# Expert-loop output path in `moe`: scatter issue, landing waits and `y` slot hand-back on the GpSimd queue

A Trainium2 kernel in raw Bass, reviewed for correctness before it was run.

## The reference

~~~python
import math
import jax, jax.numpy as jnp
from jax import lax
import numpy as np
D_MODEL = 1024
BATCH = 1
SEQ = 512
DEPTH = 1
D_RWKV = D_MODEL
RWKV_HEAD = 64
RWKV_HEADS = D_RWKV // RWKV_HEAD
LORA_W = 64
LORA_A = 64
LORA_G = 128
DECAY_SCALE = math.exp(-0.5)
GN_EPS = 64e-5
D_CONV = D_MODEL
CONV_WIDTH = 31
N_EXPERTS = 64
TOP_K = 8
N_GROUPS = 8
TOPK_GROUPS = 4
D_EXPERT = 256
D_SHARED = 256
ROUTED_SCALE = 2.5
MOE_BLOCK = 1024
N_BRANCH = 2
LN_EPS = 1e-5
RW_SPLITS = (D_RWKV, D_RWKV, D_RWKV, LORA_W, LORA_W, LORA_A, LORA_A, LORA_G)
RW_COLS = sum(RW_SPLITS)
P_TOTAL = RW_COLS + 2 * D_CONV + N_BRANCH * D_MODEL
kernel_name = "hybrid_rwkv7_conformer_moe_encoder"
def layer_norm(x, w=None, b=None, eps=LN_EPS):
    xf = x.astype(jnp.float32)
    mu = jnp.mean(xf, -1, keepdims=True)
    var = jnp.mean(jnp.square(xf - mu), -1, keepdims=True)
    y = (xf - mu) * lax.rsqrt(var + eps)
    if w is not None:
        y = y * w.astype(jnp.float32) + b.astype(jnp.float32)
    return y.astype(x.dtype)
def centred_shift(p, mu_prev, mu_next):
    p_prev = jnp.pad(p, ((0, 0), (1, 0), (0, 0)))[:, :-1]
    p_next = jnp.pad(p, ((0, 0), (0, 1), (0, 0)))[:, 1:]
    return p + mu_prev * (p_prev - p) + mu_next * (p_next - p)
def wkv7_scan(r, w, k, v, kk, a, reverse):
    B, S, H, N = r.shape
    xs = tuple(jnp.swapaxes(t, 0, 1) for t in (r, w, k, v, kk, a))
    def step(state, inp):
        r_t, w_t, k_t, v_t, kk_t, a_t = inp
        s_kk = jnp.einsum('bhvk,bhk->bhv', state, kk_t)
        new = (state * w_t[:, :, None, :]
               - s_kk[..., None] * (kk_t * a_t)[:, :, None, :]
               + v_t[..., None] * k_t[:, :, None, :])
        read = state if reverse else new
        return new, jnp.einsum('bhvk,bhk->bhv', read, r_t)
    _, ys = lax.scan(step, jnp.zeros((B, H, N, N), jnp.float32), xs, reverse=reverse)
    return jnp.swapaxes(ys, 0, 1)
def rwkv7_branch(p_rw, w0, w_up, a0, a_up, g_up, k_k, k_a, r_k, lnx_w, lnx_b):
    B, S, _ = p_rw.shape
    H, N = RWKV_HEADS, RWKV_HEAD
    f32 = jnp.float32
    idx = np.cumsum(RW_SPLITS)[:-1].tolist()
    r, k, v, wl_f, wl_b, al_f, al_b, gl = jnp.split(p_rw.astype(f32), idx, axis=-1)
    heads = lambda t: t.reshape(B, S, H, N)
    g = jax.nn.sigmoid(gl) @ g_up.astype(f32)
    kk = heads(k * k_k.astype(f32))
    kk = kk / jnp.maximum(jnp.linalg.norm(kk, axis=-1, keepdims=True), 1e-12)
    r_h, v_h = heads(r), heads(v)
    outs = []
    ks = []
    for d, (wl, al) in enumerate(((wl_f, al_f), (wl_b, al_b))):
        decay = jnp.exp(-DECAY_SCALE * jax.nn.sigmoid(w0[d].astype(f32) + jnp.tanh(wl) @ w_up[d].astype(f32)))
        a = jax.nn.sigmoid(a0[d].astype(f32) + al @ a_up[d].astype(f32))
        k_d = k * (1.0 + (a - 1.0) * k_a.astype(f32))
        ks.append(k_d)
        outs.append(wkv7_scan(r_h, heads(decay), heads(k_d), v_h, kk, heads(a), reverse=(d == 1)))
    y = outs[0] + outs[1]
    mu = jnp.mean(y, -1, keepdims=True)
    var = jnp.mean(jnp.square(y - mu), -1, keepdims=True)
    y = ((y - mu) * lax.rsqrt(var + GN_EPS)).reshape(B, S, D_RWKV) * lnx_w.astype(f32) + lnx_b.astype(f32)
    bonus = jnp.sum(r_h * heads(ks[0]) * r_k.astype(f32), -1, keepdims=True) * v_h
    return (y + bonus.reshape(B, S, D_RWKV)) * g
def conformer_conv_branch(p_conv, conv_w, conv_b, cnorm_w, cnorm_b, cpw_w, cpw_b):
    h_a, h_b = jnp.split(p_conv, 2, axis=-1)
    h = h_a * jax.nn.sigmoid(h_b)
    pad = CONV_WIDTH // 2
    h = lax.conv_general_dilated(h, conv_w[:, None, :].astype(h.dtype), window_strides=(1,),
                                 padding=[(pad, pad)], dimension_numbers=('NWC', 'WIO', 'NWC'),
                                 feature_group_count=D_CONV) + conv_b
    h = jax.nn.silu(layer_norm(h, cnorm_w, cnorm_b))
    return h @ cpw_w + cpw_b
def token_mix(u, w_in, shift_mu, w0, w_up, a0, a_up, g_up, k_k, k_a, r_k, lnx_w, lnx_b,
              conv_w, conv_b, cnorm_w, cnorm_b, cpw_w, cpw_b, gate_b, w_o):
    proj = u @ w_in
    p_rw, p_conv, p_gate = jnp.split(proj, [RW_COLS, RW_COLS + 2 * D_CONV], axis=-1)
    p_rw = centred_shift(p_rw, shift_mu[0], shift_mu[1])
    y_a = rwkv7_branch(p_rw, w0, w_up, a0, a_up, g_up, k_k, k_a, r_k, lnx_w, lnx_b).astype(u.dtype)
    y_b = conformer_conv_branch(p_conv, conv_w, conv_b, cnorm_w, cnorm_b, cpw_w, cpw_b)
    g_a, g_b = jnp.split(jax.nn.sigmoid(p_gate + gate_b.reshape(-1)), N_BRANCH, axis=-1)
    return (g_a * y_a + g_b * y_b) @ w_o
def moe_ffn(u, router_w, router_b, exp_gate, exp_up, exp_down, sh_gate, sh_up, sh_down):
    B, S, D = u.shape
    T = B * S
    f32 = jnp.float32
    ut = u.reshape(T, D)
    scores = jax.nn.sigmoid(ut.astype(f32) @ router_w.astype(f32))
    sel = scores + router_b.astype(f32)
    grp = sel.reshape(T, N_GROUPS, N_EXPERTS // N_GROUPS)
    grp_score = jnp.sum(lax.top_k(grp, 2)[0], -1)
    _, gidx = lax.top_k(grp_score, TOPK_GROUPS)
    rows = jnp.arange(T)[:, None]
    gmask = jnp.zeros((T, N_GROUPS), bool).at[rows, gidx].set(True)
    emask = jnp.repeat(gmask, N_EXPERTS // N_GROUPS, axis=1)
    _, eidx = lax.top_k(jnp.where(emask, sel, -jnp.inf), TOP_K)
    w_sel = jnp.take_along_axis(scores, eidx, axis=1)
    w_sel = w_sel / jnp.sum(w_sel, -1, keepdims=True) * ROUTED_SCALE
    gate = jnp.zeros((T, N_EXPERTS), f32).at[rows, eidx].set(w_sel)
    blk = math.gcd(T, MOE_BLOCK)
    def expert_block(args):
        ub, gb = args
        h = jax.nn.silu(jnp.einsum('td,edf->tef', ub, exp_gate)) * jnp.einsum('td,edf->tef', ub, exp_up)
        h = h * gb[..., None].astype(h.dtype)
        return jnp.einsum('tef,efd->td', h, exp_down)
    routed = lax.map(expert_block, (ut.reshape(T // blk, blk, D), gate.reshape(T // blk, blk, N_EXPERTS)))
    shared = (jax.nn.silu(ut @ sh_gate) * (ut @ sh_up)) @ sh_down
    return (routed.reshape(T, D).astype(u.dtype) + shared).reshape(B, S, D)
def setup_inputs(seed: int = 0) -> dict:
    key = jax.random.key(seed)
    ks = iter(jax.random.split(key, 48))
    L, D, E, F, Fs = DEPTH, D_MODEL, N_EXPERTS, D_EXPERT, D_SHARED
    beta = (8.0 * DEPTH) ** -0.25
    nrm = lambda shape, s: jax.random.normal(next(ks), shape, jnp.float32) * s
    uni = lambda shape, lo, hi: jax.random.uniform(next(ks), shape, jnp.float32, lo, hi)
    gain = lambda shape: 1.0 + nrm(shape, 0.05)
    return {
        "x": nrm((BATCH, SEQ, D), 1.0),
        "c": nrm((BATCH, D), 1.0),
        "ada_w": nrm((L, D, 6 * D), 0.5 * D ** -0.5),
        "ada_b": nrm((L, 6 * D), 0.02),
        "w_in": nrm((L, D, P_TOTAL), D ** -0.5),
        "shift_mu": uni((L, 2, RW_COLS), 0.0, 0.5),
        "w0": uni((L, 2, D_RWKV), -5.0, 1.0),
        "w_up": nrm((L, 2, LORA_W, D_RWKV), 0.1),
        "a0": nrm((L, 2, D_RWKV), 0.2),
        "a_up": nrm((L, 2, LORA_A, D_RWKV), 0.5 * LORA_A ** -0.5),
        "g_up": nrm((L, LORA_G, D_RWKV), LORA_G ** -0.5),
        "k_k": 0.85 + nrm((L, D_RWKV), 0.05),
        "k_a": gain((L, D_RWKV)),
        "r_k": nrm((L, RWKV_HEADS, RWKV_HEAD), 0.1),
        "lnx_w": gain((L, D_RWKV)),
        "lnx_b": nrm((L, D_RWKV), 0.02),
        "conv_w": nrm((L, CONV_WIDTH, D_CONV), CONV_WIDTH ** -0.5),
        "conv_b": nrm((L, D_CONV), 0.02),
        "cnorm_w": gain((L, D_CONV)),
        "cnorm_b": nrm((L, D_CONV), 0.02),
        "cpw_w": nrm((L, D_CONV, D), beta * D_CONV ** -0.5),
        "cpw_b": nrm((L, D), 0.02),
        "gate_b": nrm((L, N_BRANCH, D), 0.1),
        "w_o": nrm((L, D, D), beta * D ** -0.5),
        "ln1_w": gain((L, D)),
        "ln1_b": nrm((L, D), 0.02),
        "router_w": nrm((L, D, E), D ** -0.5),
        "router_b": nrm((L, E), 0.01),
        "exp_gate": nrm((L, E, D, F), D ** -0.5),
        "exp_up": nrm((L, E, D, F), D ** -0.5),
        "exp_down": nrm((L, E, F, D), beta * F ** -0.5),
        "sh_gate": nrm((L, D, Fs), D ** -0.5),
        "sh_up": nrm((L, D, Fs), D ** -0.5),
        "sh_down": nrm((L, Fs, D), beta * Fs ** -0.5),
        "ln2_w": gain((L, D)),
        "ln2_b": nrm((L, D), 0.02),
    }
def reference(x, c, ada_w, ada_b, w_in, shift_mu, w0, w_up, a0, a_up, g_up, k_k, k_a, r_k,
              lnx_w, lnx_b, conv_w, conv_b, cnorm_w, cnorm_b, cpw_w, cpw_b, gate_b, w_o,
              ln1_w, ln1_b, router_w, router_b, exp_gate, exp_up, exp_down,
              sh_gate, sh_up, sh_down, ln2_w, ln2_b):
    alpha = (2.0 * DEPTH) ** 0.25
    for l in range(DEPTH):
        mod = jax.nn.silu(c) @ ada_w[l] + ada_b[l]
        sh1, sc1, gt1, sh2, sc2, gt2 = jnp.split(mod[:, None, :], 6, axis=-1)
        u1 = layer_norm(x) * (1.0 + sc1) + sh1
        mix = token_mix(u1, w_in[l], shift_mu[l], w0[l], w_up[l], a0[l], a_up[l], g_up[l],
                        k_k[l], k_a[l], r_k[l], lnx_w[l], lnx_b[l], conv_w[l], conv_b[l],
                        cnorm_w[l], cnorm_b[l], cpw_w[l], cpw_b[l], gate_b[l], w_o[l])
        x = layer_norm(alpha * x + (1.0 + gt1) * mix, ln1_w[l], ln1_b[l])
        u2 = layer_norm(x) * (1.0 + sc2) + sh2
        ffn = moe_ffn(u2, router_w[l], router_b[l], exp_gate[l], exp_up[l], exp_down[l],
                      sh_gate[l], sh_up[l], sh_down[l])
        x = layer_norm(alpha * x + (1.0 + gt2) * ffn, ln2_w[l], ln2_b[l])
    return x
_drawn_inputs = setup_inputs
def setup_inputs(seed=0):
    import zlib
    import numpy as np
    out = dict(_drawn_inputs(seed))
    spreads = {}
    factors = {'lnx_b': 2.804, 'conv_b': 2.867, 'cnorm_b': 3.016, 'ln2_b': 2.943, 'cnorm_w': 2.823}
    for name, (base, spread) in spreads.items():
        noise = np.random.default_rng([zlib.crc32(name.encode()), seed]).standard_normal(out[name].shape)
        drawn = base * np.exp(spread * noise) if base else spread * noise
        out[name] = __import__('jax').numpy.asarray(drawn.astype(out[name].dtype))
    for name, factor in factors.items():
        out[name] = (out[name] * factor).astype(out[name].dtype)
    return out
~~~

## The kernel before

This version passed the check below.

Parts that the change does not touch are left out, as marked.

~~~python
from contextlib import ExitStack
import math
import concourse.bass as bass
from concourse import mybir
F32 = mybir.dt.float32
I32 = mybir.dt.int32
F32R = mybir.dt.float32r
ALU = mybir.AluOpType
ACT = mybir.ActivationFunctionType
AX_X = mybir.AxisListType.X
P = 128
T = 512
D = 1024
KC = D // P
TT = T // P
CW = 31
PAD = CW // 2
LN_EPS = 1e-5
RW_COLS = 3 * D + 4 * 64 + 128
MODS = 6
RW_TILES = RW_COLS // P
NPAR = 8
def hold(pool, sem, value, held):
    pool.wait_ge(sem, value)
    pool.sem_inc(held, 1)
class Chain:
    def __init__(self, eng, sem, held=None):
        self.eng, self.sem, self.n, self.trip, self.held = eng, sem, 0, 0, held
    def enter(self, trip, length):
        self.trip, self.length, self.start = trip * length, length, self.n
# ... lines 31 to 36 left out
    def wait(self, but=0):
        if self.held is None:
            self.eng.wait_ge(self.sem, self.trip + self.n - but)
        else:
            hold(self.eng, self.sem, self.trip + self.n, self.held)
    def __call__(self, ins):
        self.mark(ins)
        self.wait()
class Scope:
# ... lines 46 to 51 left out
    def sb(self, name, shape, dt=F32):
        return self.ctx.enter_context(self.nc.sbuf_tensor(f"{self.stage}_{name}", list(shape), dt))
    def ps(self, name, shape=(P, 512)):
        return self.ctx.enter_context(self.nc.psum_tensor(f"{self.stage}_{name}", list(shape), F32))
    def sem(self, name):
        self.sems.append(self.nc.alloc_semaphore(f"{self.stage}_{name}"))
        return self.sems[-1]
HD = 64
C = 64
LEVELS = 6
MASKS = {"mlow": (LEVELS, C), "mup": (LEVELS, C), "mg": (2, 2, C), "eye": (C,), "sum64": (P,), "mean64": (P,), "cmask": (T,)}
def scan_masks(nc, g, ch, mlow, mup, mg):
    sum64, mean64, cmask = (g[n] for n in ("sum64", "mean64", "cmask"))
    def keep(ap, base, pattern, mult, op=ALU.is_ge):
        ch(nc.gpsimd.affine_select(out=ap, in_=ap, compare_op=op, fill=0.0, base=base, pattern=pattern,
                                   channel_multiplier=mult))
    def same_block(ap, b, lo_half=0, half=None):
        size = 2 * b if half is None else b
        keep(ap, -lo_half, [[-2 * b, P // (2 * b)], [0, 2 * b]], 1)
        keep(ap, lo_half + size - 1, [[2 * b, P // (2 * b)], [0, 2 * b]], -1)
    def blocks(ap, b):
        return ap.rearrange("p (n c) -> p n c", c=2 * b)
    ch(nc.gpsimd.memset(mlow[:], 0.0))
    ch(nc.gpsimd.memset(mup[:], 0.0))
# ... lines 76 to 99 left out
N_COLS, N_PAR = 6, 7
def modulation_and_norm(nc, g, x, c, ada_w, ada_b, shift_mu, conv_w, conv_b, cnorm_w, cnorm_b, cpw_b, gate_b,
                        w0, a0, k_k, k_a, r_k, lnx_w, lnx_b, w_in):
    with ExitStack() as ctx:
        s = Scope(nc, ctx, "mod")
        GROUP = 512
        NG = 2 * D // GROUP
# ... lines 107 to 135 left out
        ROW_LOADS = 15
        BIAS_ROW = N_COLS * KC + 2 * RW_TILES
# ... lines 138 to 297 left out
RKV = ("r", "k", "v")
TILES = [(kind, i) for i in range(KC) for kind in ("hb", "ha")] \
# ... lines 300 to 302 left out
N_U = len(TILES)
TILES += [("cpw", n) for n in range(KC)]
RAW, SPLIT, BANKS_P, N_ST = 5, 4, 5, 4
MOD_AFTER = list(range(20, 44, 3))
# ... lines 307 to 326 left out
def projections_and_conv(nc, g, ada_w, ada_b, w_in, cpw_w, w_up, a_up):
    with ExitStack() as ctx:
        s = Scope(nc, ctx, "proj")
        N = len(TILES)
        quota, ends = tap_plan()
        E_CONV = ends[-1]
# ... lines 333 to 336 left out
        QRI, KB = [g["QRI0"], g["QRI1"]], [g["KB0"], g["KB1"]]
# ... lines 338 to 342 left out
        MG = 4 * D // KC
        MC = MG // P
# ... lines 345 to 363 left out
        S = {n: s.sem(n) for n in names}
# ... lines 365 to 428 left out
        def _(pool):
            ch = Chain(pool, S["pchain"])
            def v3(ap):
                return ap.rearrange("p (n c) -> p n c", c=C)
            def decay_and_rate(d):
                pool.wait_ge(S["th"], 2 * d + 2)
# ... lines 435 to 752 left out
NCH = T // C
PAIRS = D // P
JOBS = 2 * PAIRS
DS = math.exp(-0.5)
GN_EPS = 64e-5
NU = 4
BANKS = 5
HEADS = [slice(h * HD, (h + 1) * HD) for h in range(2)]
FILL = {0: {"A0": (("Z", 1),), "C1": (("TV", 0), ("Z", 2)), "B1": (("Z", 3), ("TV", 1)), "A1": (("Z", 4), ("TQ", 0)),
# ... lines 762 to 801 left out
def rwkv(nc, g, w_up, a_up, g_up):
    uses = BankUses().use
    with ExitStack() as ctx:
# ... lines 805 to 818 left out
        GC = g["GC"]
        QRI, KB = [g["QRI0"], g["QRI1"]], [g["KB0"], g["KB1"]]
# ... lines 821 to 826 left out
        W, AC, RP = (s.sb(n, [P, NCH, 2, C]) for n in ("W", "AC", "RP"))
# ... lines 828 to 838 left out
        S = {n: s.sem(n) for n in names}
        in_ready, wst_ready, fin_ready = ([s.sem(f"{n}{i}") for i in range(2)] for n in ("in_ready", "wst_ready", "fin_ready"))
        block = ctx.enter_context(nc.Block())
        def rep(ap, n):
            a = ap.unsqueeze(1)
            return a.broadcast_to([P, n] + list(ap.shape[1:]))
        def flat(ap):
            return ap.rearrange("p a t -> p (a t)")
        def half(X):
            return slice(NU * X, NU * X + NU)
# ... lines 849 to 895 left out
        def _(pool):
            ch = Chain(pool, S["pchain"])
            def v3(ap):
                return ap.rearrange("p (n c) -> p n c", c=C)
            def decay_and_rate(q):
                p, d = divmod(q, 2)
# ... lines 902 to 951 left out
        def _(pe):
# ... lines 953 to 1012 left out
            def values(key):
                _, J, X = key
# ... lines 1015 to 1021 left out
            def base(J, n):
                p, d = divmod(J, 2)
                c = order(d)[n]
                if n < NCH - 1:
                    by_head(sbank[n % 2][:, 0:C], Kts[d][:, c], Vtm[p % 2][:, c], True, False)
                    ins = by_head(sbank[n % 2][:, 0:C], RBs[d][:, c, 2], AC[:, c, 1], False, n == 0)
                    if n == 0:
                        ins.then_inc(S["s_full"], 1)
                y = ybank[:, c * C:(c + 1) * C]
                by_head(y, Vtm[p % 2][:, c], MKs[d][:, c, 1], True, False)
                by_head(y, AC[:, c, 1], RBs[d][:, c, 1], False, n == 0)
            def state(key):
                _, J, n = key
# ... lines 1035 to 1037 left out
                if n < NCH - 1:
                    by_head(sbank[n % 2][:, 0:C], RP[:, c, 1], Sb[:, n % 2], False, True).then_inc(S["s_full"], 1)
                ins = by_head(ybank[:, c * C:(c + 1) * C], Sb[:, n % 2], RP[:, c, 0], False, True)
                if n == NCH - 1:
                    ins.then_inc(S["y_full"], 1)
# ... lines 1043 to 1335 left out
E = 64
F_EXP = 256
GROUPS, PER_GROUP = 8, 8
TOP_GROUPS, TOP_K = 4, 8
ROUTED_SCALE = 2.5
ALPHA = 2.0 ** 0.25
BF16 = mybir.dt.bfloat16
MAX_BLOCKS = (T * TOP_K - E) // P + E
SLOTS = 2
TRIPS = (MAX_BLOCKS - 1) // 2
OVER = MAX_BLOCKS - E + 3
NBT = E + OVER
BIG = 1e30
NO_ROW = 65536
GRP, GCOLS = 3, 4
FIRST_OWN, OWN = 7, 4
ON_PE = 5
def row_of(vec):
    return vec.partition_broadcast(P)
def mix_and_route(nc, g, x, w_o, ln1_w, ln1_b, router_w, router_b, sh_gate, sh_up, sh_down):
    with ExitStack() as ctx:
# ... lines 1357 to 1378 left out
        A = s.sb("A", [P, TT, E])
# ... lines 1380 to 1392 left out
        M = s.sb("M", [E, OVER])
# ... lines 1394 to 1404 left out
        def _(sp):
# ... lines 1406 to 1415 left out
            for t in range(TT):
                sp.wait_ge(u2_ready, t + 1)
                sp.dma_start(g["u2d"][t * P:(t + 1) * P], xs[:, t]).then_inc(u2_out, 16)
            sp.wait_ge(mixed, TT)
            sp.dma_start(g["shd"], sh_down[0].rearrange("(c p) n -> p c n", p=P)).then_inc(shd_in, 16)
# ... lines 1421 to 1454 left out
        def _(pe):
# ... lines 1456 to 1494 left out
            for t in range(TT):
                o = bank[3][:, t * E:(t + 1) * E]
                for i in range(t):
                    nc.tensor.matmul(o, ones[:], A[:, i], start=(i == 0), stop=False)
                nc.tensor.matmul(o, before[:], A[:, t], start=(t == 0), stop=True).then_inc(pos_done, 1)
            shared_up(1, 0)
# ... lines 1501 to 1531 left out
                ch(nc.vector.reciprocal(rstd[:, n:n + 1], rstd[:, n:n + 1]))
                return nc.vector.tensor_scalar(dst, src, mv[:, 0:1], rstd[:, n:n + 1], ALU.subtract, ALU.mult)
            for t in range(TT):
                v.wait_ge(mixed, t + 1)
                for h in range(2):
                    hs_ = slice(h * 512, (h + 1) * 512)
                    nc.vector.tensor_tensor(tmp[:, hs_], bank[2 * t + h][:], rows[:, 0, hs_], ALU.mult).then_inc(mix_read, 1)
                v.wait_ge(mix_read, 2 * t + 2)
                ch(nc.vector.scalar_tensor_tensor(xs[:, t], xs[:, t], ALPHA, tmp[:], ALU.mult, ALU.add))
                ch(norm(xs[:, t], tmp[:], 2 * t))
                ch(nc.vector.tensor_tensor(tmp[:], tmp[:], rows[:, 1], ALU.mult))
                ch(nc.vector.tensor_tensor(g["x1"][:, t], tmp[:], rows[:, 2], ALU.add))
                if t >= 2:
                    v.wait_ge(u2_ready, t - 1)
                norm(g["x1"][:, t], u2n[:, t % 2], 2 * t + 1).then_inc(u2_normed, 1)
            for n in range(2 * TT):
                t, h = n // 2, n % 2
                v.wait_ge(tp_done, n + 1)
                nc.vector.tensor_copy(u2T[:, 4 * h:4 * h + 4, t * P:(t + 1) * P],
                                      bank[n % 2][:].rearrange("p (k t) -> p k t", k=4)).then_inc(tp_read, 1)
            v.wait_ge(rt_in, 32)
            v.wait_ge(consts, 4 + SLOTS)
            for t in range(TT):
                v.wait_ge(score, t + 1)
                ch(nc.vector.tensor_tensor(sel[:, t], sc[:, t], rb[:], ALU.add))
                for q in range(GROUPS):
                    ch.mark(nc.vector.max(m8[:, t, q], sel[:, t, q * PER_GROUP:(q + 1) * PER_GROUP]))
                ch.wait()
                ch(nc.vector.tensor_tensor(gsx[:, t, 4:12], m8[:, t, :, 0], m8[:, t, :, 1], ALU.add))
                ch(nc.vector.max(t8[:, t], gsx[:, t]))
                ch(nc.vector.match_replace(gr[:, t], t8[:, t], gsx[:, t], -BIG))
                ch(nc.vector.tensor_scalar(gr[:, t], gr[:, t], -BIG / 2, -BIG, ALU.is_gt, ALU.mult))
                gv = gr[:, t, 4:12].unsqueeze(2).broadcast_to([P, GROUPS, PER_GROUP])
                ch(nc.vector.tensor_tensor(sel[:, t].rearrange("p (q n) -> p q n", q=GROUPS),
                                           sel[:, t].rearrange("p (q n) -> p q n", q=GROUPS), gv, ALU.add))
                ch(nc.vector.max(t8[:, t], sel[:, t]))
                ch(nc.vector.match_replace(er[:, t], t8[:, t], sel[:, t], -3e38))
                ch(nc.vector.tensor_scalar(A[:, t], er[:, t], -2e38, None, ALU.is_lt))
                v.sem_inc(a_ready, 1)
                ch(nc.vector.tensor_tensor(wgt[:, t], sc[:, t], A[:, t], ALU.mult))
                ch(nc.vector.tensor_reduce(ws[:, t:t + 1], wgt[:, t], AX_X, ALU.add))
                ch(nc.vector.reciprocal(ws[:, t:t + 1], ws[:, t:t + 1]))
                ch.mark(nc.vector.tensor_scalar(wgt[:, t], wgt[:, t], ws[:, t:t + 1], ROUTED_SCALE, ALU.mult, ALU.mult))
                ch.mark(nc.vector.tensor_tensor_scan(rk[:, t], ones[:, 0:E], A[:, t], 0.0, ALU.mult, ALU.add))
            def shared_product(f):
                v.wait_ge(h_done, 2 * f + 2)
                v.wait_ge(sh_silu, f + 1)
                nc.vector.tensor_tensor(hT[:, f], hs[:, f], bank[5 + 2 * f][:], ALU.mult).then_inc(up_read, 1)
            v.wait_ge(mixed, TT)
            shared_product(0)
            v.wait_ge(cnt_done, 1)
            for j in range(3):
                ch.mark(nc.vector.tensor_scalar(cnt[:, j:j + 1], bank[2][0:E, 0:1], float(P * (j + 1)), None, ALU.is_gt))
            ch.wait()
            ch(nc.vector.tensor_reduce(nb[:], cnt[:], AX_X, ALU.add))
            v.sem_inc(nb_ready, 1)
            for t in range(TT):
                v.wait_ge(pos_done, TT)
                nc.vector.scalar_tensor_tensor(g["pos"][:, :, t], bank[3][:, t * E:(t + 1) * E], 1.0, A[:, t],
                                               ALU.add, ALU.mult).then_inc(pos_read, 1)
            def own(c):
                return g["own"][:, :, :, c].rearrange("p e t -> p t e")
            ch.mark(nc.vector.tensor_tensor(own(0), rk[:], A[:], ALU.subtract))
            ch(nc.vector.tensor_copy(own(1), wgt[:]))
            ch(nc.vector.tensor_tensor(rest[:], wgt[:], own(1), ALU.subtract))
            ch(nc.vector.tensor_copy(own(2), rest[:]))
            ch.mark(nc.vector.tensor_tensor(own(3), rest[:], own(2), ALU.subtract))
            ch.mark(nc.vector.memset(g["c0"][:, 0:E], 0.0))
            ch(nc.vector.tensor_copy(g["table"][0:1, 0:E], iob[0:1]))
            v.wait_ge(ci_done, 1)
            ch(nc.vector.tensor_copy(ci[:], bank[0][0:E, 0:1]))
            ch.mark(nc.vector.tensor_scalar(M[:], iob[:, 0:OVER], ci[:], None, ALU.is_ge))
            ch(nc.vector.tensor_scalar(nbr[:], ones[0:E], nb[:], None, ALU.mult))
            v.sem_inc(m_ready, 1)
            shared_product(1)
            v.wait_ge(eb_done, 1)
            ch.mark(nc.vector.tensor_scalar(g["table"][0:1, E:NBT], bank[1][0:1, 0:OVER], float(E - 1), None, ALU.min))
            ch.mark(nc.vector.tensor_scalar(g["table"][0:1, NBT:NBT + 1], bank[1][0:1, P:P + 1], float(E - 1), None, ALU.add))
            ch(nc.vector.tensor_tensor(g["c0"][:, E:NBT], place[:, 0:OVER], bank[1][:, E:E + OVER], ALU.subtract))
            ch(nc.vector.tensor_scalar(g["c0"][:, E:NBT], g["c0"][:, E:NBT], float(P), None, ALU.mult))
def moe(nc, g, exp_gate, exp_up, exp_down, ln2_w, ln2_b):
    with ExitStack() as ctx:
        s = Scope(nc, ctx, "moe")
        raw = [s.sb(f"raw{p}", [P, 2, KC, F_EXP]) for p in range(SLOTS)]
        w_hi = [s.sb(f"w_hi{p}", [P, KC, 2, F_EXP], F32R) for p in range(SLOTS)]
        w_lo = [s.sb(f"w_lo{p}", [P, KC, 2, F_EXP], F32R) for p in range(SLOTS)]
        wd = [s.sb(f"wd{p}", [P, 2, D]) for p in range(SLOTS)]
        xg = [s.sb(f"xg{p}", [P, D]) for p in range(SLOTS)]
        x_hi, x_lo = (s.sb(n, [P, KC, P], F32R) for n in ("x_hi", "x_lo"))
        S_ = s.sb("S", [P, TT, P], BF16)
        pos = s.sb("pos", [P, TT])
        hs, hm = s.sb("hs", [P, F_EXP]), s.sb("hm", [P, F_EXP])
        hT = s.sb("hT", [P, 2, P])
        y = [s.sb(f"y{p}", [P, D]) for p in range(SLOTS)]
        val = s.sb("val", [P, NBT, GRP])
        idx = [s.sb(f"idx{p}", [P, 1], I32) for p in range(SLOTS)]
        sidx = [s.sb(f"sidx{p}", [P, 1], I32) for p in range(SLOTS)]
        pH = s.ps("pH")
        pX = [s.ps(f"pX{h}") for h in range(2)]
        pY = [s.ps(f"pY{h}") for h in range(2)]
        pT, pI = s.ps("pT"), s.ps("pI")
        g_in, u_in, d_in, gathered, scattered, y_free = ([s.sem(f"{n}{p}") for p in range(SLOTS)] for n in (
            "g_in", "u_in", "d_in", "gathered", "scattered", "y_free"))
        (s_built, i_done, i_ready, x_zero, x_turned, x_high, x_split, w_high, w_split, h_done, silu_done, hm_done,
         h_turned, h_read, d_done, y0_read, y1_read, dch, held, rows_in) = (s.sem(n) for n in (
             "s_built i_done i_ready x_zero x_turned x_high x_split w_high w_split h_done silu_done hm_done "
             "h_turned h_read d_done y0_read y1_read dch held rows_in").split())
        block = ctx.enter_context(nc.Block())
        def count(eng):
            return eng.value_load(g["table"][0:1, NBT:NBT + 1], min_val=E - 1, max_val=MAX_BLOCKS - 1)
        def expert(eng, b):
            return bass.ds(eng.value_load(g["table"][0:1, bass.ds(b, 1)], min_val=0, max_val=E - 1), 1)
        def blocks(eng, first, body, last):
            m = count(eng)
            first()
            with eng.Fori(0, TRIPS) as i:
                with eng.If(2 * i + 1 < m):
                    body(2 * i + 1, 1, i)
                    body(2 * i + 2, 0, i + 1)
            half = m // 2
            last(2 * half + 1, half)
            return half + 1
        @block.sync
        def _(sp):
            def load_up(b, p, e):
                sp.dma_start(raw[p][:, 0], exp_gate[0, e].rearrange("a (p k) f -> p (a k) f", p=P)).then_inc(g_in[p], 16)
                sp.dma_start(raw[p][:, 1], exp_up[0, e].rearrange("a (p k) f -> p (a k) f", p=P)).then_inc(u_in[p], 16)
            def load_down(b, p, e):
                sp.dma_start(wd[p][:], exp_down[0, e].rearrange("a (p c) d -> p (a c) d", p=P)).then_inc(d_in[p], 16)
            for b in range(2):
                load_up(b, b, slice(b, b + 1))
                load_down(b, b, slice(b, b + 1))
            for n, vec in enumerate((g["mod"][0][5 * D:6 * D], ln2_w[0], ln2_b[0])):
                sp.dma_start(g["last_rows"][:, n], row_of(vec)).then_inc(rows_in, 16)
            m = count(sp)
            sp.wait_ge(w_split, 4)
            load_up(2, 0, slice(2, 3))
            def body(b, p, after):
                e, following = expert(sp, b), expert(sp, b + 1)
                sp.wait_ge(w_split, 4 * b)
                load_up(b + 1, 1 - p, following)
                sp.wait_ge(d_done, 2 * after)
                load_down(b, p, e)
            with sp.Fori(0, TRIPS) as i:
                with sp.If(2 * i + 1 < m):
                    body(2 * i + 2, 0, 2 * i + 1)
                    body(2 * i + 3, 1, 2 * i + 2)
            sp.wait_ge(rows_in, 48)
        @block.gpsimd
        def _(pool):
            def gather(b, q):
                hold(pool, i_ready, b + 1, held)
                pool.indirect_dma_start(out=xg[q][:], out_offset=None, in_=g["u2d"][:],
                                        in_offset=bass.IndirectOffsetOnAxis(ap=idx[q][:, 0:1], axis=0),
                                        bounds_check=T - 1, oob_is_err=False).then_inc(gathered[q], 16)
            def scatter(b, q, n):
                hold(pool, y0_read, b + 2, held)
                hold(pool, y1_read, b + 2, held)
                pool.indirect_dma_start(out=g["ybuf"][:], out_offset=bass.IndirectOffsetOnAxis(ap=sidx[q][:, 0:1], axis=0),
                                        in_=y[q][:], in_offset=None, bounds_check=T * TOP_K - 1, oob_is_err=False) \
                    .then_inc(scattered[q], 16)
                hold(pool, scattered[q], 16 * (n + 1), held)
                pool.sem_inc(y_free[q], 1)
            for q in range(SLOTS):
                nc.gpsimd.memset(xg[q][:], 0.0).then_inc(x_zero, 1)
            pool.wait_ge(x_zero, SLOTS)
            for q in range(SLOTS):
                gather(q, q)
            hold(pool, x_turned, 2, held)
            gather(2, 0)
            def first():
                hold(pool, x_turned, 4, held)
                gather(3, 1)
            def body(b, p, i):
                hold(pool, x_turned, 2 * b + 4, held)
                gather(b + 3, 1 - p)
                scatter(b - 1, 1 - p, i + (p - 1))
            def last(b, i):
                scatter(b - 1, 0, i)
                scatter(b, 1, i)
            half = blocks(pool, first, body, last)
            pool.wait_ge(gathered[0], 16 * (half + 1))
            pool.wait_ge(gathered[1], 16 * (half + 1))
            pool.wait_ge(g_in[0], 16 * (half + 1))
            pool.wait_ge(u_in[0], 16 * (half + 1))
        @block.tensor
        def _(pe):
            hm3 = hm[:].rearrange("t (p c) -> t c p", c=2)
            def indices(b, q):
                pe.wait_ge(s_built, b + 1)
                for t in range(TT):
                    ins = nc.tensor.matmul(pI[:, 0:GRP * GCOLS], S_[:, t], g["rhs"][:, q, t], start=(t == 0), stop=(t == TT - 1))
                ins.then_inc(i_done, 1)
            def turn_x(b, q, n):
                pe.wait_ge(gathered[q], 16 * (n + 1))
                x3 = xg[q][:].rearrange("t (p k) -> t k p", k=KC)
                for h in range(2):
                    for k in range(4):
                        ins = nc.tensor.transpose(pX[h][:, k * P:(k + 1) * P], x3[:, 4 * h + k], g["ident"][:])
                    ins.then_inc(x_turned, 1)
            def hidden(b, p):
                pe.wait_ge(x_split, 2 * b + 2)
                pe.wait_ge(hm_done, b + 1)
                for k in range(KC):
                    if k % 2 == 0:
                        pe.wait_ge(w_split, 4 * b + k // 2 + 1)
                    for n, (a, w) in enumerate(((x_hi, w_hi), (x_hi, w_lo), (x_lo, w_hi))):
                        ins = nc.tensor.matmul(pH[:], a[:, k], w[p][:, k].rearrange("p w f -> p (w f)"),
                                               start=(k == 0 and n == 0), stop=(k == KC - 1 and n == 2))
                ins.then_inc(h_done, 1)
            def down(b, q, n):
                pe.wait_ge(h_read, b + 1)
                pe.wait_ge(d_in[q], 16 * (n + 1))
                for h, used in ((0, y0_read), (1, y1_read)):
                    pe.wait_ge(used, b + 1)
                    for f in range(2):
                        ins = nc.tensor.matmul(pY[h][:], hT[:, f], wd[q][:, f, h * 512:(h + 1) * 512], start=(f == 0), stop=(f == 1))
                    ins.then_inc(d_done, 1)
            def turn_hidden(b):
                pe.wait_ge(hm_done, b + 2)
                for f in range(2):
                    ins = nc.tensor.transpose(pT[:, f * P:(f + 1) * P], hm3[:, f], g["ident"][:])
                ins.then_inc(h_turned, 1)
            for sem in (hm_done, y0_read, y1_read, *y_free):
                pe.sem_inc(sem, 1)
            for b in range(3):
                if b > 0:
                    pe.wait_ge(i_ready, b)
                indices(b, b % 2)
            turn_x(0, 0, 0)
            def first():
                hidden(0, 0)
                pe.wait_ge(i_ready, 3)
                indices(3, 1)
                turn_x(1, 1, 0)
                turn_hidden(0)
            def body(b, p, i):
                hidden(b, p)
                pe.wait_ge(i_ready, b + 3)
                indices(b + 3, 1 - p)
                turn_x(b + 1, 1 - p, i + p)
                down(b - 1, 1 - p, i + (p - 1))
                turn_hidden(b)
            def last(b, i):
                hidden(b, 1)
                down(b - 1, 0, i)
                turn_hidden(b)
                down(b, 1, i)
            blocks(pe, first, body, last)
        @block.scalar
        def _(act):
            def high(b, p, n):
                act.wait_ge(g_in[p], 16 * (n + 1))
                act.wait_ge(u_in[p], 16 * (n + 1))
                for c in range(4):
                    ks = slice(2 * c, 2 * c + 2)
                    nc.scalar.activation(w_hi[p][:, ks].rearrange("p k w f -> p w k f"), raw[p][:, :, ks], ACT.Copy) \
                       .then_inc(w_high, 1)
            def read_x(b):
                for h in range(2):
                    act.wait_ge(x_turned, 2 * b + h + 1)
                    nc.scalar.activation(x_hi[:, 4 * h:4 * h + 4], pX[h][:].rearrange("p (k t) -> p k t", k=4), ACT.Copy) \
                       .then_inc(x_high, 1)
            def silu(b):
                act.wait_ge(h_done, b + 1)
                nc.scalar.activation(hs[:], pH[:, 0:F_EXP], ACT.Silu).then_inc(silu_done, 1)
            def read_hidden(b):
                act.wait_ge(h_turned, b + 1)
                nc.scalar.activation(hT[:], pT[:, 0:2 * P].rearrange("p (f t) -> p f t", f=2), ACT.Copy).then_inc(h_read, 1)
            def read_y(b, q, n):
                act.wait_ge(d_done, 2 * b + 1)
                act.wait_ge(i_ready, b + 1)
                act.wait_ge(y_free[q], n + 1)
                nc.scalar.activation(y[q][:, 0:512], pY[0][:], ACT.Copy, scale=val[:, bass.ds(b, 1), 2]).then_inc(y0_read, 1)
            high(0, 0, 0)
            read_x(0)
            def first():
                high(1, 1, 0)
                silu(0)
                read_x(1)
                read_hidden(0)
            def body(b, p, i):
                high(b + 1, 1 - p, i + p)
                silu(b)
                read_x(b + 1)
                read_y(b - 1, 1 - p, i + (p - 1))
                read_hidden(b)
            def last(b, i):
                silu(b)
                read_y(b - 1, 0, i)
                read_hidden(b)
                read_y(b, 1, i)
            blocks(act, first, body, last)
        @block.vector
        def _(v):
            ch = Chain(v, dch)
            def match(b, q):
                e = expert(v, b)
                ch.mark(nc.vector.tensor_copy(g["rhs"][:, q, :, FIRST_OWN:FIRST_OWN + OWN], g["own"][:, e].rearrange("p a t c -> p (a t) c")))
                ch(nc.vector.tensor_scalar(pos[:], g["pos"][:, e].rearrange("p a t -> p (a t)"),
                                           g["c0"][:, bass.ds(b, 1)], None, ALU.subtract))
                for t in range(TT):
                    ins = nc.vector.tensor_scalar(S_[:, t], g["place"][:], pos[:, t:t + 1], None, ALU.is_equal)
                    if t < TT - 1:
                        ch.mark(ins)
                ch.wait()
                ins.then_inc(s_built, 1)
            def rows(b, q):
                v.wait_ge(i_done, b + 1)
                ch(nc.vector.tensor_reduce(val[:, bass.ds(b, 1)].rearrange("p a c -> p (a c)"), pI[:, 0:GRP * GCOLS].rearrange("p (a c) -> p a c", a=GRP), AX_X, ALU.add))
                nc.vector.tensor_scalar(idx[q][:], val[:, bass.ds(b, 1), 0], float(NO_ROW), None, ALU.add).then_inc(i_ready, 1)
            def low(b, p):
                for c in range(4):
                    ks = slice(2 * c, 2 * c + 2)
                    v.wait_ge(w_high, 4 * b + c + 1)
                    nc.vector.tensor_tensor(w_lo[p][:, ks].rearrange("p k w f -> p w k f"), raw[p][:, :, ks],
                                            w_hi[p][:, ks].rearrange("p k w f -> p w k f").bitcast(F32), ALU.subtract) \
                      .then_inc(w_split, 1)
            def x_low(b):
                for h in range(2):
                    v.wait_ge(x_high, 2 * b + h + 1)
                    nc.vector.tensor_tensor(x_lo[:, 4 * h:4 * h + 4], pX[h][:].rearrange("p (k t) -> p k t", k=4),
                                            x_hi[:, 4 * h:4 * h + 4].bitcast(F32), ALU.subtract).then_inc(x_split, 1)
            def product(b):
                v.wait_ge(silu_done, b + 1)
                nc.vector.tensor_tensor(hm[:], hs[:], pH[:, F_EXP:2 * F_EXP], ALU.mult).then_inc(hm_done, 1)
            def read_y(b, q, n):
                v.wait_ge(y_free[q], n + 1)
                v.wait_ge(d_done, 2 * b + 2)
                ch.mark(nc.vector.tensor_scalar(sidx[q][:], val[:, bass.ds(b, 1), 1], float(NO_ROW), None, ALU.add))
                nc.vector.tensor_scalar(y[q][:, 512:D], pY[1][:], val[:, bass.ds(b, 1), 2], None, ALU.mult).then_inc(y1_read, 1)
            for b in range(2):
                match(b, b)
                rows(b, b)
            match(2, 0)
            low(0, 0)
            x_low(0)
            rows(2, 0)
            def first():
                match(3, 1)
                low(1, 1)
                product(0)
                x_low(1)
                rows(3, 1)
            def body(b, p, i):
                ch.enter(b - 1, 7)
                match(b + 3, 1 - p)
                low(b + 1, 1 - p)
                product(b)
                x_low(b + 1)
                rows(b + 3, 1 - p)
                read_y(b - 1, 1 - p, i + (p - 1))
                assert ch.n - ch.start == ch.length, ch.n - ch.start
                ch.n = ch.start
            def last(b, i):
                ch.enter(b - 1, 7)
                product(b)
                read_y(b - 1, 0, i)
                read_y(b, 1, i)
                v.wait_ge(y1_read, b + 2)
            blocks(v, first, body, last)
            v.wait_ge(rows_in, 48)
            nc.vector.tensor_scalar(g["last_rows"][:, 0], g["last_rows"][:, 0], 1.0, None, ALU.add)
def last_norm(nc, g, out):
    with ExitStack() as ctx:
        s = Scope(nc, ctx, "last")
        rows = g["last_rows"]
        yb = s.sb("yb", [P, TT, TOP_K, D])
        acc = s.sb("acc", [P, TT, D])
        st = s.sb("st", [P, TT, 2, 6])
        mv = s.sb("mv", [P, TT, 2])
        rstd, shift = s.sb("rstd", [P, TT]), s.sb("shift", [P, TT])
        bank = [s.ps(f"bank{i}") for i in range(8)]
        (normed, scaled, last_ready, var_done, std_done, ready, out_ready, stored, dve, summed, paired) = (s.sem(n) for n in (
            "normed scaled last_ready var_done std_done ready out_ready stored dve summed paired").split())
        yb_in = [s.sem(f"yb_in{n}") for n in range(2 * TT)]
        block = ctx.enter_context(nc.Block())
        @block.sync
        def _(sp):
# ... lines 1911 to 1922 left out
        def _(pe):
            for t in range(TT):
                for h in range(2):
                    for f in range(2):
                        nc.tensor.matmul(bank[2 * t + h][:], g["u1T"][:, f, t * P:(t + 1) * P],
                                         g["shd"][:, f, h * 512:(h + 1) * 512], start=(f == 0), stop=False)
            for t in range(TT):
                pe.wait_ge(yb_in[2 * t], 16)
                for h in range(2):
                    for k in range(ON_PE):
                        ins = nc.tensor.matmul(bank[2 * t + h][:], g["ident"][:], yb[:, t, k, h * 512:(h + 1) * 512],
                                               start=False, stop=(k == ON_PE - 1))
                    ins.then_inc(summed, 1)
        @block.scalar
# ... lines 1937 to 1985 left out
_INS = """x c ada_w ada_b w_in shift_mu w0 w_up a0 a_up g_up k_k k_a r_k lnx_w lnx_b conv_w conv_b cnorm_w
cnorm_b cpw_w cpw_b gate_b w_o ln1_w ln1_b router_w router_b exp_gate exp_up exp_down sh_gate sh_up sh_down
ln2_w ln2_b""".split()
def hybrid_encoder_layer(nc, a, out):
    with ExitStack() as ctx:
        ctx.enter_context(nc.allow_non_contiguous_dma("columns of parameters"))
        def sb(name, shape, dt=F32):
            return ctx.enter_context(nc.sbuf_tensor(name, shape, dt))
# ... lines 1994 to 2001 left out
        for name, shape in (("mod", (1, MODS * D)), ("rkv", (3, KC, P, T)), ("lora", (3, P, T)), ("gate", (2, KC, P, T)),
                            ("yb", (KC, P, T)), ("u2d", (T, D)), ("ybuf", (T * TOP_K, D))):
            g[name] = nc.dram_tensor(f"scratch_{name}", shape, F32, kind="Internal").ap()
        with ExitStack() as until_scan:
            for name, shape in MASKS.items():
                g[name] = until_scan.enter_context(nc.sbuf_tensor(name, [P, *shape], F32))
            for name, shape in (("cols", (N_COLS, KC)), ("mu", (3, RW_TILES)), ("cwT", (KC, CW)), ("par", (PAIRS, NPAR)),
                                ("lnx", (2, PAIRS))):
                g[name] = until_scan.enter_context(nc.sbuf_tensor(name, [P, *shape], F32))
            constants(nc, g)
            for name, shape in (("pre", (2 * KC * 512,)), ("lo", (3, T)), ("inb0", (3, T)), ("wst0", (2, P)), ("GC", (4, NCH))):
                g[name] = until_scan.enter_context(nc.sbuf_tensor(name, [P, *shape], F32))
# ... lines 2014 to 2021 left out
            with ExitStack() as until_products:
                for name, n, dt in (("w", RAW, F32), ("w_hi", SPLIT, F32R), ("w_lo", SPLIT, F32R)):
                    g[name] = until_products.enter_context(nc.sbuf_tensor(name, [P, n, KC, P], dt))
                for name in ("u_hi", "u_lo"):
                    g[name] = until_products.enter_context(nc.sbuf_tensor(name, [P, KC, T], F32R))
# ... lines 2027 to 2044 left out
def kernel(**inputs):
    import numpy as _np
    import concourse.bacc as _bacc
    from concourse.bass_utils import run_bass_kernel_spmd as _run
    nc = _bacc.Bacc("TRN2", target_bir_lowering=False, num_devices=1)
    arrays, args = {}, {}
    for name in _INS:
        arr = _np.ascontiguousarray(inputs[name])
        arrays[f"in_{name}"] = arr
        args[name] = nc.dram_tensor(f"in_{name}", arr.shape, mybir.dt.from_np(arr.dtype), kind="ExternalInput").ap()
    out = nc.dram_tensor("out", (1, T, D), F32, kind="ExternalOutput").ap()
# ... lines 2056 to 2059 left out
~~~

## The change

The GpSimd queue used to issue each expert block's scatter and stand still until it had landed. The new version splits this into `scatter`, which only issues, and `landed`, which waits for the other slot's older scatter and returns that slot through `y_free`. A scatter can then stay in flight while the next block's gather and waits proceed. To keep the loop body uniform, slot 1 gets one preliminary DMA into `y[1]`, which counts as its zeroth landing on `scattered[1]` and replaces the initial credit that the tensor engine gave `y_free[1]`.

~~~diff
--- before.py
+++ after.py
@@ -1683,33 +1683,43 @@
                 hold(pool, i_ready, b + 1, held)
                 pool.indirect_dma_start(out=xg[q][:], out_offset=None, in_=g["u2d"][:],
                                         in_offset=bass.IndirectOffsetOnAxis(ap=idx[q][:, 0:1], axis=0),
                                         bounds_check=T - 1, oob_is_err=False).then_inc(gathered[q], 16)
-            def scatter(b, q, n):
+            def scatter(b, q):
                 hold(pool, y0_read, b + 2, held)
                 hold(pool, y1_read, b + 2, held)
                 pool.indirect_dma_start(out=g["ybuf"][:], out_offset=bass.IndirectOffsetOnAxis(ap=sidx[q][:, 0:1], axis=0),
                                         in_=y[q][:], in_offset=None, bounds_check=T * TOP_K - 1, oob_is_err=False) \
                     .then_inc(scattered[q], 16)
-                hold(pool, scattered[q], 16 * (n + 1), held)
+            def landed(q, times):
+                hold(pool, scattered[q], 16 * times, held)
                 pool.sem_inc(y_free[q], 1)
+            def fill_slot_1():
+                pool.indirect_dma_start(out=y[1][:], out_offset=None, in_=g["u2d"][:],
+                                        in_offset=bass.IndirectOffsetOnAxis(ap=idx[1][:, 0:1], axis=0),
+                                        bounds_check=T - 1, oob_is_err=False).then_inc(scattered[1], 16)
             for q in range(SLOTS):
                 nc.gpsimd.memset(xg[q][:], 0.0).then_inc(x_zero, 1)
             pool.wait_ge(x_zero, SLOTS)
             for q in range(SLOTS):
                 gather(q, q)
+            fill_slot_1()
             hold(pool, x_turned, 2, held)
             gather(2, 0)
             def first():
                 hold(pool, x_turned, 4, held)
                 gather(3, 1)
             def body(b, p, i):
                 hold(pool, x_turned, 2 * b + 4, held)
                 gather(b + 3, 1 - p)
-                scatter(b - 1, 1 - p, i + (p - 1))
+                scatter(b - 1, 1 - p)
+                landed(p, i + p)
             def last(b, i):
-                scatter(b - 1, 0, i)
-                scatter(b, 1, i)
+                scatter(b - 1, 0)
+                landed(1, i + 1)
+                scatter(b, 1)
+                landed(0, i + 1)
+                landed(1, i + 2)
             half = blocks(pool, first, body, last)
             pool.wait_ge(gathered[0], 16 * (half + 1))
             pool.wait_ge(gathered[1], 16 * (half + 1))
             pool.wait_ge(g_in[0], 16 * (half + 1))
@@ -1751,9 +1761,9 @@
                 pe.wait_ge(hm_done, b + 2)
                 for f in range(2):
                     ins = nc.tensor.transpose(pT[:, f * P:(f + 1) * P], hm3[:, f], g["ident"][:])
                 ins.then_inc(h_turned, 1)
-            for sem in (hm_done, y0_read, y1_read, *y_free):
+            for sem in (hm_done, y0_read, y1_read, y_free[0]):
                 pe.sem_inc(sem, 1)
             for b in range(3):
                 if b > 0:
                     pe.wait_ge(i_ready, b)
~~~

## The check

The check is the build for the chip, then a run in the instruction-level simulator with its race detector on. The run must end, and the outputs must be finite and agree with the reference within bounds. The ways it can end:

A. it passes
B. a data race: two accesses to the same memory (SBUF, PSUM or DRAM) that nothing orders, a PSUM bank conflict among them
C. a semaphore race: a wait that different increments can meet, or an increment or clear that is not ordered with a wait and can change what the wait sees
D. deadlock or hang: instructions wait on each other for ever, whether the build finds the cycle, the simulator stops, or the run times out
E. NaN or inf turns up in an output or on the way
F. wrong values: finite, but they differ from the reference by more than the check allows
G. a read of memory that was never written or still holds another tile's data, or an access out of bounds
H. the build refuses the kernel: no space, an operand or instruction that the hardware rules do not allow, or a check of the builder such as low-precision accumulation
I. the chip stops the program with an error

## The review, before the run

**Counts on `scattered`.** Body `2i+1` has p=1. It issues `scatter(2i, 0)`, bringing `scattered[0]` to 16(i+1), then runs `landed(1, i+1)`. For i=0 that wait is met by the fill; later it is met by `scatter(2i-1, 1)`, because the fill shifts slot 1 by one. Body `2i+2` receives i+1 and p=0. It issues `scatter(2i+1, 1)`, bringing `scattered[1]` to 16(i+2), then runs `landed(0, i+1)`. `last` ends with `landed(0, half+1)` and `landed(1, half+2)`, exactly the totals. Each slot's semaphore has one DMA in flight at a time, so no wait is met by the wrong increment.

**Counts on `y_free`.** Slot 0 starts at 1 from the tensor engine, and `read_y(2i, 0, i)` needs i+1, which `landed(0, i)` supplies in body `2i`. Slot 1 starts at 0, and `read_y(2i+1, 1, i)` needs i+1, which `landed(1, i+1)` supplies in body `2i+1`. In `last`, slot 1 needs half+1, and `landed(1, i + 1)` stands before `scatter(b, 1)`. No cycle is found: that landing follows only `scatter(2i, 0)`, whose `y` values need an older credit.

**`y[q]` and `sidx[q]`.** Both are rewritten only after `y_free[q]`, so a slot's scatter or the fill has landed first. The fill leaves out-of-range rows of `y[1]` unwritten, but `read_y` writes the full tile before any scatter reads it. No NaN path is seen.

**Build.** The fill has the same operand form as `gather`, and the loop-dependent waits of `landed` have the same form as before. The fill's read of `idx[1]` follows `gather(1, 1)`, which held on `i_ready` 2, so the indices exist.

**`idx[1]`, the least trusted place.** The fill reads `idx[1]` after `gather(1, 1)` is issued, and reports only on `scattered[1]`. The next writer is the vector engine's `rows(3, 1)` in `first()`:
- `nc.vector.tensor_scalar(idx[q][:], ...)` follows `x_low(1)`, hence `x_high` 4, `x_turned` 4 and `gathered[1]` 16.
- That chain proves that `gather(1, 1)` finished. The fill is a later DMA on another semaphore and is not covered.
- `i_done` 4 comes from `indices(3, 1)`, which needs `i_ready` 3, `s_built` 4 and `hidden(0, 0)`. None of these depends on GpSimd passing the fill.
- The first wait that sees the fill is `landed(1, 1)` in body 1. On GpSimd it comes after `gather(3, 1)`, which itself needs `rows(3, 1)`.

So the fill's index read and the write of `idx[1]` have no order. In time the fill probably reads early enough, so values would come out right. A detector working from semaphore order should still report it. Before the change every `idx` reader signalled `gathered[q]`, which protected this reuse.

**`ybuf`.** Formerly each scatter landed before the next was issued. Now `scatter(2i, 0)` can overlap `scatter(2i-1, 1)`, both with `out=g["ybuf"][:]`. Their real rows should be disjoint and padding is dropped by the bounds check. A detector that takes the whole output pattern would see two unordered writes. The Trainium skill's DMA page says that sharing a queue or engine does not order two DMAs, so issue order is no defence. At the end both slots are waited for, so `last_norm` reads complete data.

**Numerics.** The arithmetic is unchanged.

Chances: A 0.28, B 0.62, C 0.03, D 0.02, E 0.01, F 0.01, G 0.01, H 0.01, I 0.01.

Forecast: B

## The result

The version failed with a data race.

~~~text
RaceCondition: Single-core race (core 0)
WRITE(moe_idx1) without proper synchronization with prior op READ(moe_idx1) that updates moe_scattered1 to 16, but this WRITE only waited on moe_scattered1 >= 0 since its last clear or decrement (360 increments before that are not counted).
Prior Instruction I-17377 :  PL DMACopy out=[dt.float32@moe_y1_set:[[1024, 128], [1, 1024]]] in=[dt.float32@scratch_u2d_set:[[1024, 512], [1, 1024]], dt.int32@moe_idx1_set:[[1, 128], [1, 1]], R[Pool_val_511_17375]] queue=qPoolDynamic mode=Copy oob_is_err=False cce_op=AluOpType.bypass single_packet=False ant_dge_precooked=False  update:S[moe_scattered1]+=16
Current Instruction I-18198 : DVE TensorScalarPtr wait:S[moe_dch]>=24 out=[dt.int32@moe_idx1_set:[[1, 128], [1, 1]]] in=[dt.float32@moe_val_set+9:[[294, 128], [3, 1]], 65536] op0=AluOpType.add reverse0=False op1=AluOpType.bypass reverse1=False apply_transpose=False is_tensor_scalar_addr=False is_scalar_tensor_tensor=False is_tensor_tensor_scan=False negate_second_output=False  update:S[moe_i_ready]++1
~~~

## The repair

A later version passed the same check. Against the failing version:

~~~diff
--- before.py
+++ after.py
@@ -1620,18 +1620,19 @@
         x_hi, x_lo = (s.sb(n, [P, KC, P], F32R) for n in ("x_hi", "x_lo"))
         S_ = s.sb("S", [P, TT, P], BF16)
         pos = s.sb("pos", [P, TT])
         hs, hm = s.sb("hs", [P, F_EXP]), s.sb("hm", [P, F_EXP])
         hT = s.sb("hT", [P, 2, P])
         y = [s.sb(f"y{p}", [P, D]) for p in range(SLOTS)]
         val = s.sb("val", [P, NBT, GRP])
         idx = [s.sb(f"idx{p}", [P, 1], I32) for p in range(SLOTS)]
         sidx = [s.sb(f"sidx{p}", [P, 1], I32) for p in range(SLOTS)]
+        first_row = s.sb("first_row", [P, 1], I32)
         pH = s.ps("pH")
         pX = [s.ps(f"pX{h}") for h in range(2)]
         pY = [s.ps(f"pY{h}") for h in range(2)]
         pT, pI = s.ps("pT"), s.ps("pI")
         g_in, u_in, d_in, gathered, scattered, y_free = ([s.sem(f"{n}{p}") for p in range(SLOTS)] for n in (
             "g_in", "u_in", "d_in", "gathered", "scattered", "y_free"))
         (s_built, i_done, i_ready, x_zero, x_turned, x_high, x_split, w_high, w_split, h_done, silu_done, hm_done,
          h_turned, h_read, d_done, y0_read, y1_read, dch, held, rows_in) = (s.sem(n) for n in (
              "s_built i_done i_ready x_zero x_turned x_high x_split w_high w_split h_done silu_done hm_done "
@@ -1689,23 +1690,24 @@
                 hold(pool, y1_read, b + 2, held)
                 pool.indirect_dma_start(out=g["ybuf"][:], out_offset=bass.IndirectOffsetOnAxis(ap=sidx[q][:, 0:1], axis=0),
                                         in_=y[q][:], in_offset=None, bounds_check=T * TOP_K - 1, oob_is_err=False) \
                     .then_inc(scattered[q], 16)
             def landed(q, times):
                 hold(pool, scattered[q], 16 * times, held)
                 pool.sem_inc(y_free[q], 1)
             def fill_slot_1():
                 pool.indirect_dma_start(out=y[1][:], out_offset=None, in_=g["u2d"][:],
-                                        in_offset=bass.IndirectOffsetOnAxis(ap=idx[1][:, 0:1], axis=0),
+                                        in_offset=bass.IndirectOffsetOnAxis(ap=first_row[:, 0:1], axis=0),
                                         bounds_check=T - 1, oob_is_err=False).then_inc(scattered[1], 16)
             for q in range(SLOTS):
                 nc.gpsimd.memset(xg[q][:], 0.0).then_inc(x_zero, 1)
-            pool.wait_ge(x_zero, SLOTS)
+            nc.gpsimd.memset(first_row[:], 0).then_inc(x_zero, 1)
+            pool.wait_ge(x_zero, SLOTS + 1)
             for q in range(SLOTS):
                 gather(q, q)
             fill_slot_1()
             hold(pool, x_turned, 2, held)
             gather(2, 0)
             def first():
                 hold(pool, x_turned, 4, held)
                 gather(3, 1)
             def body(b, p, i):
~~~

## Which parts matter

Each of these was run through the same check:

- only the part of the repair at lines 1629 to 1629 (from `pH = s.ps("pH")`) of the failing version: failed with a data race, as before
- the repair without its part at lines 1698 to 1698 (from `in_offset=bass.IndirectOffsetOnAxis(ap=idx[1][:, 0:1], axis=0),`) of the failing version: failed with a data race, as before
- the repair without its part at lines 1702 to 1702 (from `pool.wait_ge(x_zero, SLOTS)`) of the failing version: read memory that it had not written, or went out of bounds ("RuntimeError: Attempt to read data for sbuf tensor moe_first_row (id: 163) accessed memory that's potentially conflicting with /   - proj_part (line 53, ")

## Why

The race lies between `fill_slot_1` and the vector engine's `rows(3, 1)`. The fill is an indirect DMA that takes its indices from `ap=idx[1][:, 0:1]` and reports only through `.then_inc(scattered[1], 16)`. The tool's prior instruction matches it: a Pool `DMACopy` with output `moe_y1`, reading `moe_idx1` and updating `moe_scattered1` to 16.

The current instruction can be counted out. Each `match` adds 5 to the vector chain (two for `rhs` and `pos`, three for the marked `S_` instructions), and each `rows` adds 1. These counts agree with the asserted body length of 7, which is `match` 5, `rows` 1 and `read_y` 1.
- The prologue's `match` and `rows` for blocks 0 and 1 bring the chain to 12.
- `match(2, 0)` and `rows(2, 0)` bring it to 18.
- In `first()`, `match(3, 1)` brings it to 23 and the reduction in `rows(3, 1)` to 24.

The write that waits for `moe_dch` 24 and increments `moe_i_ready` is therefore `nc.vector.tensor_scalar(idx[q][:], ...)` in `rows(3, 1)`, with q=1.

What precedes that write is `x_low(1)`, hence `x_high` 4, `x_turned` 4 and `gathered[1]` 16. That proves `gather(1, 1)` complete, and before the change it was the only earlier reader of `idx[1]`. The fill is a second reader on another semaphore. The first wait on that semaphore is `landed(1, 1)` in body 1. On the GpSimd queue it stands after `gather(3, 1)`, which itself waits for `rows(3, 1)`. The vector engine has learnt nothing of `scattered[1]`, which is the message's "only waited on moe_scattered1 >= 0".

The repair gives the fill an index tile of its own, in three parts:
- `first_row = s.sb("first_row", [P, 1], I32)` supplies the tile. Alone it changes nothing: that run raced as before.
- `ap=first_row[:, 0:1]` in the fill removes the second reader of `idx[1]`, and this part removes the race. Without it the race stays.
- `nc.gpsimd.memset(first_row[:], 0).then_inc(x_zero, 1)` with `pool.wait_ge(x_zero, SLOTS + 1)` writes the tile and orders that write before the DMA. Without it the run stopped on a read of `moe_first_row`, memory that the message calls potentially conflicting with `proj_part`.

This is a cure. `first_row` is written once, waited for, and not rewritten inside `moe`, so the unordered pair no longer exists. Index 0 is also in range for all 128 partitions.

The repair leaves the split of `scatter` and `landed`, the counts on `y_free` and the overlapping scatters into `ybuf` untouched, and the repaired version passed with them. The evidence does not settle why the checker accepts the two scatters in flight together, nor what the "360 increments before that are not counted" were. A vector wait for `scattered[1]` 16 before `rows(3, 1)` might also have ordered the pair; not run.

## On a chip

By the code, probably only the checker objects. If the fill read `idx[1]` late, it would fetch other rows or have them dropped by the bounds check, and `read_y` rewrites all of `y[1]` before any scatter reads it; nothing was run on a chip.

## The review in hindsight

The forecast and the place were both right. The deciding step was to ask what the wait chain before `rows(3, 1)` proves: "That chain proves that `gather(1, 1)` finished. The fill is a later DMA on another semaphore and is not covered." The tool named that read and that write.

Two smaller points fall short. The review argued that values would come out right because "the fill probably reads early enough". The stronger ground stood earlier in the review itself, under `y[q]` and `sidx[q]`, and was not joined to this step: the fill's data is filler, and `read_y` on the scalar and vector engines overwrites both halves of `y[1]` before the first `scatter(1, 1)`, so the timing of the index read does not matter to the values.

The second suspicion, the overlapping scatters into `ybuf`, was not what this check objects to. The repaired version keeps them and passes. The review left that possibility open and did not rest the forecast on it alone.

## What to carry to other kernels

When a DMA is added, list everything it reads, index tiles included, and find the next writer of each. A guard built on an earlier reader's semaphore says nothing about a later reader that reports on another semaphore, even when both DMAs were issued back to back from one queue. A start-up DMA that exists only for its count or its filler can be given an operand of its own, written and waited for beforehand and left alone until the DMA has landed; here the run without that write stopped on the read of the tile.
